# A change to a kernel

A Trainium2 kernel in Tile. Each change is traced through the code before it is run; then its result is given, and at the end why.

## The inputs

From the reference program:

~~~python
D_MODEL = 2048
BATCH = 1
SEQ = 256
DEPTH = 1
D_MIX = D_MODEL
HEAD_DIM = 64
NSA_HEADS = 16
NSA_KV_GROUPS = 2
NSA_REP = NSA_HEADS // NSA_KV_GROUPS
NSA_WIDTH = NSA_HEADS * HEAD_DIM
KV_WIDTH = NSA_KV_GROUPS * HEAD_DIM
CMP_BLOCK = 32
CMP_STRIDE = 16
CMP_HIDDEN = 256
SEL_BLOCK = 64
SEL_TOPK = 16
WINDOW = 512
Q_BLOCK = 128
FORCED_SCORE = 1.0e4
SSM_WIDTH = D_MIX - NSA_WIDTH
SSM_HEADDIM = 64
SSM_HEADS = SSM_WIDTH // SSM_HEADDIM
SSM_GROUPS = 4
SSM_REP = SSM_HEADS // SSM_GROUPS
SSM_STATE = 128
CONV_WIDTH = 4
CHUNK = 256
XBC_WIDTH = SSM_WIDTH + 2 * SSM_GROUPS * SSM_STATE
ROPE_THETA = 500000.0
ROT_DIM = HEAD_DIM // 4
N_EXPERT_GROUPS = 4
EXPERTS_PER_GROUP = 8
N_EXPERTS = N_EXPERT_GROUPS * EXPERTS_PER_GROUP
EXPERT_TOPK = 2
D_EXPERT = 512
MOE_BLOCK = 128
DEEPNORM_ALPHA = (2 * DEPTH) ** 0.25
DEEPNORM_BETA = (8 * DEPTH) ** -0.25
NORM_EPS = 1e-5
PROJ_WIDTHS = (NSA_WIDTH, 6 * KV_WIDTH, 3 * NSA_HEADS, SSM_WIDTH, XBC_WIDTH, SSM_HEADS)
~~~

The reference program's inputs, by name, type and shape:

~~~text
x: float32 [1, 256, 2048]
positions: int32 [1, 256]
w_in: float32 [1, 2048, 4928]
cmp_k_pe: float32 [1, 32, 64]
cmp_k_w1: float32 [1, 2048, 256]
cmp_k_b1: float32 [1, 256]
cmp_k_w2: float32 [1, 256, 64]
cmp_v_pe: float32 [1, 32, 64]
cmp_v_w1: float32 [1, 2048, 256]
cmp_v_b1: float32 [1, 256]
cmp_v_w2: float32 [1, 256, 64]
conv_w: float32 [1, 4, 1, 2048]
conv_b: float32 [1, 2048]
dt_bias: float32 [1, 16]
a_log: float32 [1, 16]
d_skip: float32 [1, 16]
ssm_norm_w: float32 [1, 1024]
w_out: float32 [1, 2048, 2048]
ln1_g: float32 [1, 2048]
ln1_b: float32 [1, 2048]
w_router_group: float32 [1, 2048, 4]
b_router_group: float32 [1, 4]
w_router_expert: float32 [1, 2048, 32]
b_router_expert: float32 [1, 32]
w_gate: float32 [1, 32, 2048, 512]
w_up: float32 [1, 32, 2048, 512]
w_down: float32 [1, 32, 512, 2048]
ln2_g: float32 [1, 2048]
ln2_b: float32 [1, 2048]
~~~

## The kernel

This version passes the check below. Parts that the changes do not touch are left out, as marked.

~~~python
import math
from contextlib import ExitStack
import numpy as np
import concourse.bass as bass
import concourse.tile as tile
from concourse import mybir
from concourse._compat import with_exitstack
F32 = mybir.dt.float32
F32R = mybir.dt.float32r
BF16 = mybir.dt.bfloat16
I32 = mybir.dt.int32
AF = mybir.ActivationFunctionType
OP = mybir.AluOpType
X = mybir.AxisListType.X
PSUM = bass.MemoryType.PSUM
P = 128
T = 256
D = 2048
KT = D // P
NEG = -1.0e30
ALPHA = 2.0 ** 0.25
# ... lines 22 to 25 left out
TWO_PI_2 = float(np.float32(2 * math.pi - 6.28125))
TWO_PI_3 = float(np.float32(2 * math.pi - 6.28125 - float(np.float32(2 * math.pi - 6.28125))))
MAGIC = 12582912.0
NE = 32
CAP = 64
FE = 512
# ... lines 32 to 35 left out
QS = (14, 15)
KS = 16
YN_HI, YN_LO = 17, 18
XBC = (19, 20)
XTOK = (19, 20)
EARLY, CMP = 16, 19
CW1 = ((14, 15), (17, 18))
KHL, QHL = 20, (17, 20)
DXS, U2, ZS = 14, 15, 16
# ... lines 45 to 52 stand in the diff
def block_kernel(ctx: ExitStack, tc: tile.TileContext, I: dict, out: bass.AP):
    nc = tc.nc
    pe, dve, act, pool = nc.tensor, nc.vector, nc.scalar, nc.gpsimd
    consts = ctx.enter_context(tc.tile_pool(name="consts", bufs=1))
    big = ctx.enter_context(tc.tile_pool(name="big", bufs=1))
    ps = ctx.enter_context(tc.tile_pool(name="ps", bufs=1, space=PSUM))
    ctx.enter_context(tc.manual_schedule())
# ... lines 60 to 66 stand in the diff
    w_in, w_out = I["w_in"][0], I["w_out"][0]
    x_tok = [slot(XTOK[a], f"xtok{a}") for a in range(2)]
    def load_x(c):
        for a in range(2):
            nc.sync.dma_start(x_tok[a][:, c * 512:(c + 1) * 512], I["x"][0][a * P:(a + 1) * P, c * 512:(c + 1) * 512])
    early = slot(EARLY, "early")
    w_gd = early[:, :KT * 64].rearrange("p (k c) -> p k c", c=64)
    ident = consts.tile([P, P], F32, name="ident")
    dve.memset(ident, 1.0)
    pool.affine_select(ident, ident, pattern=[[1, P]], compare_op=OP.is_equal, fill=0.0, base=0,
                       channel_multiplier=-1)
    fctx = ExitStack()
# ... lines 79 to 84 stand in the diff
    nc.scalar.dma_start(pos_i, I["positions"][0].rearrange("(a p) -> p a", p=P))
    posc_i = fr.tile([16, 1], I32, name="posc_i")
    dve.memset(posc_i, 0)
    pa = I["positions"]
    nc.scalar.dma_start(posc_i[0:15, :], bass.AP(tensor=pa.tensor, offset=pa.offset + 31, ap=[[16, 15], [1, 1]]))
    dtb = fr.tile([P, 16], F32, name="dtb")
    nega = fr.tile([P, 16], F32, name="nega")
    dsk = fr.tile([P, 16], F32, name="dsk")
    cw2v = fr.tile([P, 2, 64], F32, name="cw2v")
    off, at = {}, 0
    for n, r in rows:
        off[n] = at
        at += r
    def load_gd(c):
        r = slice(512 * c, 512 * (c + 1))
        nc.sync.dma_start(w_gd[:, 4 * c:4 * c + 4, 0:48], w_in[r, 1792:1840].rearrange("(k p) c -> p k c", p=P))
        nc.sync.dma_start(w_gd[:, 4 * c:4 * c + 4, 48:64], w_in[r, 4912:4928].rearrange("(k p) c -> p k c", p=P))
    def load_small():
# ... lines 103 to 108 stand in the diff
        nc.gpsimd.dma_start(cw2v, I["cmp_v_w2"][0].rearrange("(k p) c -> p k c", p=P))
        nc.gpsimd.dma_start(ln1[:, 0], I["ln1_g"][0].rearrange("(p k) -> p k", p=P))
        nc.gpsimd.dma_start(ln1[:, 1], I["ln1_b"][0].rearrange("(p k) -> p k", p=P))
    identb = consts.tile([P, P], BF16, name="identb")
    identr = consts.tile([P, P], F32R, name="identr")
    maskb = consts.tile([P, P], BF16, name="maskb")
    dve.memset(maskb, 0.0)
    pool.affine_select(maskb, maskb, pattern=[[-1, P]], compare_op=OP.is_ge, fill=NEG, base=0,
                       channel_multiplier=1)
    sel = consts.tile([P, 2, 64], F32, name="sel")
    dve.memset(sel, 1.0)
    for j in range(2):
        pool.affine_select(sel[:, j], sel[:, j], pattern=[[-2, 64]], compare_op=OP.is_equal, fill=0.0, base=-j,
                           channel_multiplier=1)
    tri = consts.tile([P, T], F32, name="tri")
    dve.memset(tri, 1.0)
    pool.affine_select(tri, tri, pattern=[[1, T]], compare_op=OP.is_ge, fill=0.0, base=0,
                       channel_multiplier=-1)
    cm01 = consts.tile([P, 2, 16], F32, name="cm01")
    dve.memset(cm01, 1.0)
    pool.affine_select(cm01, cm01, pattern=[[P, 2], [-16, 16]], compare_op=OP.is_ge, fill=0.0, base=-31,
                       channel_multiplier=1)
    blockm = consts.tile([P, 8], F32, name="blockm")
    dve.memset(blockm, 1.0)
    pool.affine_select(blockm, blockm, pattern=[[-16, 8]], compare_op=OP.is_ge, fill=0.0, base=0,
                       channel_multiplier=1)
    pool.affine_select(blockm, blockm, pattern=[[16, 8]], compare_op=OP.is_ge, fill=0.0, base=15,
                       channel_multiplier=-1)
    oh2 = early[:64, 1408:1440].rearrange("p (j c) -> p j c", j=2)
    dve.memset(oh2, 1.0)
    for j in range(2):
        pool.affine_select(oh2[:, j], oh2[:, j], pattern=[[-1, 16]], compare_op=OP.is_equal, fill=0.0, base=-32 * j,
                           channel_multiplier=1)
    psel2 = early[:, 1280:1408].rearrange("p (j v c) -> p j v c", j=2, v=2)
    dve.memset(psel2, 1.0)
    for j in range(2):
        pool.affine_select(psel2[:, j], psel2[:, j], pattern=[[-64, 2], [-1, 32]], compare_op=OP.is_equal, fill=0.0,
                           base=-32 * j, channel_multiplier=1)
    psel = consts.tile([P, 2, 32], F32, name="psel")
    dve.tensor_add(psel, psel2[:, 0], psel2[:, 1])
    ones = consts.tile([P, P], F32, name="ones")
    dve.memset(ones, 1.0)
    onesb = consts.tile([P, P], BF16, name="onesb")
    dve.memset(onesb, 1.0)
    strictb = consts.tile([P, P], BF16, name="strictb")
    dve.memset(strictb, 1.0)
    pool.affine_select(strictb, strictb, pattern=[[1, P]], compare_op=OP.is_gt, fill=0.0, base=0,
                       channel_multiplier=-1)
# ... lines 157 to 163 stand in the diff
    pool.iota(bi, pattern=[[1, 8]], base=0, channel_multiplier=0, allow_small_or_imprecise_dtypes=True)
    ln1 = consts.tile([P, 2, KT], F32, name="ln1")
    dve.tensor_copy(identb, ident)
    dve.tensor_copy(identr, ident)
    cmneg = consts.tile([P, 2, 16], F32, name="cmneg")
    dve.tensor_scalar(cmneg, cm01, -1.0, -NEG, op0=OP.add, op1=OP.mult)
    ohr = consts.tile([64, 16], F32R, name="ohr")
    dve.tensor_add(ohr, oh2[:, 0], oh2[:, 1])
    chunks = [("a", 1024, 320), ("kv", 1280, 512), ("q0", 0, 512), ("q1", 512, 512)]
# ... lines 173 to 177 left out
    def load(i):
# ... lines 179 to 181 left out
        src = w_out if n[0] == "o" else w_in
# ... lines 183 to 205 left out
    xh = [slot(XT_HI[h], f"xh{h}", F32R).rearrange("p (k t) -> p k t", t=T) for h in range(2)]
    xl = [slot(XT_LO[h], f"xl{h}", F32R).rearrange("p (k t) -> p k t", t=T) for h in range(2)]
    def x_t(c):
        for a in range(2):
            pt = bank("t", "p_xt")
            for k in range(4):
                pe.transpose(pt[:, k * P:(k + 1) * P], x_tok[a][:, (4 * c + k) * P:(4 * c + k + 1) * P], ident)
            ptv = pt.rearrange("p (k t) -> p k t", k=4)
            k0 = 4 * (c % 2)
            hi = xh[c // 2][:, k0:k0 + 4, a * P:(a + 1) * P]
            act.copy(hi, ptv)
            dve.tensor_tensor(xl[c // 2][:, k0:k0 + 4, a * P:(a + 1) * P], ptv, f(hi), op=OP.subtract)
    cw1 = []
    def load_cw1():
        for kv, sl in enumerate(CW1):
            src = I["cmp_k_w1" if kv == 0 else "cmp_v_w1"][0].rearrange("(k p) c -> p k c", p=P)
            tl = [slot(s, "cw1").rearrange("p (k c) -> p k c", c=256) for s in sl]
# ... lines 223 to 235 stand in the diff
        ang = fr.tile([n, cols, 2, 8], F32, name=name + "_ang")
        for j in range(8):
            dve.tensor_scalar(ang[:, :, :, j], pf.to_broadcast([n, cols, 2]), float(INV_FREQ[j]), None, op0=OP.mult)
        k = fr.tile([n, cols, 2, 8], F32, name=name + "_k")
        dve.tensor_scalar(k[:, :, 0], ang[:, :, 0], 1.0 / (2 * math.pi), 0.25, op0=OP.mult, op1=OP.add)
        dve.tensor_scalar(k[:, :, 1], ang[:, :, 1], 1.0 / (2 * math.pi), None, op0=OP.mult)
        dve.tensor_scalar(k, k, MAGIC, None, op0=OP.add)
        dve.tensor_scalar(k, k, -MAGIC, None, op0=OP.add)
        kf = k.rearrange("p a b c -> p (a b c)")
        af = ang.rearrange("p a b c -> p (a b c)")
        for c in (TWO_PI_1, TWO_PI_2, TWO_PI_3):
            dve.scalar_tensor_tensor(af, kf, -c, af, op0=OP.mult, op1=OP.add)
        dve.tensor_scalar(ang[:, :, 0], ang[:, :, 0], math.pi / 2, None, op0=OP.add)
        dve.tensor_scalar(ang, ang, 3.1415925, -3.1415925, op0=OP.min, op1=OP.max)
        act.activation(tab, ang, AF.Sin)
    def rope(dst, src, cos, sin, tmp):
        x1, x2 = src[..., 0:8], src[..., 8:16]
        dve.tensor_mul(tmp[..., 0:8], x2, sin)
        dve.tensor_mul(tmp[..., 8:16], x1, sin)
# ... lines 255 to 262 left out
    def mm(i):
# ... lines 264 to 271 left out
        if n[0] in "xz":
            for j in range(4):
                dst = pb[j // 2][:, (j % 2) * T:(j % 2 + 1) * T]
                s = slice(j * P, (j + 1) * P)
                for k in range(4):
                    kt = 4 * k4 + k
                    pe.matmul(dst, hi[:, k, s], xk(xh, kt), start=(first and k == 0 and j % 2 == 0), stop=False,
                              skip_group_check=True)
                    pe.matmul(dst, hi[:, k, s], xk(xl, kt), start=False, stop=False, skip_group_check=True)
                    pe.matmul(dst, lo[:, k, s], xk(xh, kt), start=False, stop=(last and k == 3),
                              skip_group_check=True)
        else:
            for a in range(2):
                s = slice(a * P, (a + 1) * P)
                dst = pb[a][:, :w]
# ... lines 287 to 305 left out
    acc = {}
    stats = {}
    def evac(n):
# ... lines 309 to 318 left out
        elif n == "kv":
            for a in range(2):
# ... lines 321 to 327 left out
                tmp = wk.tile([P, 2, 2, 16], F32, name="krt", tag="qrt")
# ... lines 329 to 336 left out
        elif n[0] == "q":
            for a in range(2):
# ... lines 339 to 343 left out
                tmp = wk.tile([P, 8, 16], F32, name="qrt")
                src = wk.tile([P, 8, 16], F32, name="qrs")
# ... lines 346 to 351 left out
        elif n[0] == "x":
# ... lines 353 to 357 left out
            for b in range(2):
                cts = [4 * q4 + 2 * b + j for j in range(2)]
                src = [pb[b][:, j * T:(j + 1) * T] for j in range(2)]
                dst = [xbc[q4 // 2][:, ct % 8] for ct in cts]
# ... lines 362 to 387 left out
        act.activation(gf, gf, AF.Exp, scale=-1.0)
# ... lines 389 to 394 left out
        act.activation(dneg, dneg, AF.Ln, bias=1.0)
# ... lines 396 to 411 left out
        zero = wk.tile([64, T], F32, name="zero", tag="w1")
# ... lines 413 to 450 left out
        pt = bank("t", "p_hidt")
# ... lines 452 to 537 left out
    def cmp_probs_t(g):
        pt = bank("t", "p_pct")
# ... lines 540 to 543 left out
    PR, PT = {}, {}
    def scores(h):
        g, hh = h // 8, h % 8
        pr = wk.tile([P, 2, 2, T], F32, name="pr")
        nm = wk.tile([P, 2, 2], F32, name="nm")
# ... lines 549 to 567 left out
    def probs_t(h):
        pr = PR.pop(h)
        PT[h] = wk.tile([P, 2, 384], F32, name="pT")
        for y in range(2):
            pt = bank("t", "p_pt")[:, :384]
# ... lines 573 to 576 left out
    def heads_out(hp):
# ... lines 578 to 589 left out
        pe.matmul(po, vcb[g][:, 2 * hq:2 * hq + 2].rearrange("p h d -> p (h d)"), pcT[g], start=False, stop=True,
                  skip_group_check=True)
# ... lines 592 to 598 left out
    def xs_t(j, a):
# ... lines 600 to 602 left out
        pt = bank("t", "p_xs")
# ... lines 604 to 630 left out
    def heads_y(i):
        dc, dxs, u2 = ssm.pop(("dc", i)), ssm["dxs"], ssm["u2"]
        py = bank("o", "p_y")[:, :T]
        for u in range(2):
            pe.matmul(py[64 * u:64 * u + 64, :], dxs[:, 0, 2 * i + u], dc[:, u, :T], start=True, stop=False,
                      skip_group_check=True)
        for u in range(2):
            pe.matmul(py[64 * u:64 * u + 64, P:], dxs[:, 1, 2 * i + u], dc[:, u, T:], start=False, stop=True,
                      skip_group_check=True)
# ... lines 640 to 650 left out
    def group_norm(g):
        u2 = ssm["u2"]
        if g == 0:
            yh["1"] = slot(YS_HI, "ys_hi", F32R).rearrange("p (c t) -> p c t", t=T)
            yl["1"] = slot(YS_LO, "ys_lo", F32R).rearrange("p (c t) -> p c t", t=T)
        sq = wk.tile([P, 2, T], F32, name="sq", tag="w2")
        act.activation(sq, u2[:, 2 * g:2 * g + 2], AF.Square)
        pv = bank("t", "p_var")[:, :T]
        for n in range(2):
            pe.matmul(pv, ones, sq[:, n], start=(n == 0), stop=(n == 1))
        rs = wk.tile([P, T], F32, name="rs", tag="w1")
        act.activation(rs, pv, AF.Sqrt, scale=1.0 / 256.0, bias=epsc)
        dve.reciprocal(rs, rs)
        nw0 = off["ssm_norm_w"]
        for i in (2 * g, 2 * g + 1):
            dve.scalar_tensor_tensor(u2[:, i], u2[:, i], pcol[:, nw0 + i:nw0 + i + 1], rs, op0=OP.mult, op1=OP.mult)
            act.copy(yh["1"][:, i], u2[:, i])
            dve.tensor_tensor(yl["1"][:, i], u2[:, i], f(yh["1"][:, i]), op=OP.subtract)
    def reload_x():
        for a in range(2):
# ... lines 671 to 676 stand in the diff
    at_piece(0, x_t, 1)
    at_piece(1, x_t, 2)
    at_piece(2, x_t, 3)
    at_piece(2, load_cw1)
    at_piece(2, rope_table, cs, pos_i, P, 2, "cs")
    at_piece(3, rope_table, csc, posc_i, 16, 1, "csc")
    at_piece(3, params)
    at_piece(4, cmp_blocks, 0)
    at_piece(5, cmp_blocks, 1)
    at_piece(5, gates_dt)
    at_piece(8, cmp_hidden)
    at_piece(9, cmp_gelu)
    at_piece(9, keys_t, 0)
    at_piece(9, cmp_values_rep, 0)
    at_piece(10, cmp_keys)
    at_piece(10, cmp_values, 0)
    at_piece(11, keys_t, 1)
    at_piece(11, cmp_keys_t)
    at_piece(11, decay_sums)
# ... lines 696 to 700 left out
    at_piece(19, queries_t, 1, 1)
    at_piece(20, cmp_scores, 1)
    at_piece(24, cmp_values_rep, 1)
    for h in range(16):
        at_piece(16 + h, probs_t, h)
        if h % 2:
            at_piece(17 + h, heads_out, h // 2)
    at_piece(25, cmp_values, 1)
    at_piece(25, cmp_probs_t, 1)
    for h in range(16):
        at_piece(14 + h, scores, h)
    at_piece(32, xbc_silu)
    for j in range(2):
        for a in range(2):
            at_piece(33 + j, xs_t, j, a)
    for i in range(8):
        at_piece(34 + i, decays, i)
        at_piece(36 + i, heads_y, i)
    at_piece(39, reload_x)
# ... lines 720 to 725 stand in the diff
    load_small()
    for i in range(NP):
        split(i + 2)
# ... lines 729 to 870 stand in the diff
            for u in range(2):
# ... lines 872 to 894 stand in the diff
            for u in range(2):
                s = slice(64 * u, 64 * u + 64)
                dve.tensor_scalar(S[:, a, s], S[:, a, s], wt[:, a, 2 * pr + u:2 * pr + u + 1], None, op0=OP.mult)
        pt = bank("o", "p_sw")[:, :T]
        for a in range(2):
            pe.transpose(pt[:, a * P:(a + 1) * P], S[:, a], ident)
# ... lines 901 to 933 stand in the diff
                tl = [ring["tiles"].pop((nm, 2 * pr + u, q)) for u in range(2)]
                for k in range(4):
                    kk = 4 * q + k
# ... lines 937 to 951 stand in the diff
        aT = mw.tile([P, 4, P], F32, name="aT")
        act.copy(aT, pt.rearrange("p (q s) -> p q s", q=4))
        late = None
        for c in range(4):
            tl = [ring["tiles"].pop(("d", 2 * pr + u, c)) for u in range(2)]
            py = bank("acc", "p_dn")
            for q in range(4):
# ... lines 959 to 1003 stand in the diff
        e = nc.values_load(tabi[0:1, bass.ds(b, 1)], engines=[mybir.EngineType.SP], min_val=0, max_val=NE - 1)
        indb = ov.tile([P, NE], F32, name="indb")
        dve.tensor_copy(indb, ind[:, bass.ds(b, 1), :].rearrange("p o e -> p (o e)"))
        baseb = ov.tile([P, 1], F32, name="baseb")
        dve.tensor_copy(baseb, base[:, bass.ds(b, 1)])
        S = ov.tile([P, 2, P], F32, name="oS", tag="S")
        rs = ov.tile([P, 2, 2], F32, name="ors")
        for a in range(2):
            t1 = ov.tile([P, NE], F32, name="ot1")
            dve.tensor_mul(t1, R[:, a], indb)
            dve.reduce_sum(rs[:, a, 0:1], t1, axis=X)
            dve.tensor_sub(rs[:, a, 0:1], rs[:, a, 0:1], baseb)
# ... lines 1016 to 1023 stand in the diff
        for a in range(2):
            pe.transpose(pt[:, a * P:(a + 1) * P], S[:, a], ident)
        swT = ov.tile([P, T], F32, name="oswT", tag="swT")
        act.copy(swT, pt)
        pg, pu = bank("s", "p_gate"), bank("s", "p_up")
        n = 0
        for src, pp in ((wgate, pg), (wup, pu)):
            for q in range(4):
                t = slot(n % 4, "w_o")
                n += 1
                nc.sync.dma_start(t, src[bass.ds(e, 1)].rearrange("o (p q k) f -> p (o q) (k f)", p=P, q=4)[:, q])
                t = t.rearrange("p (k f) -> p k f", f=FE)
                for k in range(4):
                    kk = 4 * q + k
                    pe.matmul(pp, xg[:, kk], t[:, k], start=(kk == 0), stop=(kk == KT - 1))
        am = ov.tile([P, FE], F32, name="oam", tag="am")
        act.activation(am, pg, AF.Silu)
        dve.tensor_mul(am, am, pu)
        pt = bank("o", "p_at")
        for q in range(4):
            pe.transpose(pt[:, q * P:(q + 1) * P], am[:, q::4], ident)
        aT = ov.tile([P, 4, P], F32, name="oaT", tag="aT")
        act.copy(aT, pt.rearrange("p (q s) -> p q s", q=4))
        for c in range(4):
            t = slot(n % 4, "w_o").rearrange("p (f d) -> p f d", f=4)
            n += 1
            nc.sync.dma_start(t, wdown[bass.ds(e, 1)].rearrange("o (p f) d -> p (o f) d", p=P)[:, :, c * 512:(c + 1) * 512])
# ... lines 1051 to 1070 stand in the diff
_INS = ['x', 'positions', 'w_in', 'cmp_k_pe', 'cmp_k_w1', 'cmp_k_b1', 'cmp_k_w2', 'cmp_v_pe', 'cmp_v_w1',
        'cmp_v_b1', 'cmp_v_w2', 'conv_w', 'conv_b', 'dt_bias', 'a_log', 'd_skip', 'ssm_norm_w', 'w_out', 'ln1_g',
        'ln1_b', 'w_router_group', 'b_router_group', 'w_router_expert', 'b_router_expert', 'w_gate', 'w_up',
        'w_down', 'ln2_g', 'ln2_b']
def kernel(**inputs):
    import concourse.bacc as bacc
    from concourse.bass_utils import run_bass_kernel_spmd
    nc = bacc.Bacc("TRN2", target_bir_lowering=False, num_devices=1)
    arrays, aps = {}, {}
# ... lines 1080 to 1088 left out
~~~

## The check

Each version is built for the chip and then run in the instruction-level simulator with its race detector on. The run must end, and the outputs must be finite and agree with the reference within bounds. A version can fail by a data race, a semaphore race, a deadlock, NaN or inf, wrong values, a read of memory that it has not written, or a refusal by the build. The simulator fills memory that was never written with NaN and refuses most reads of bytes that still belong to an earlier tile. Tile gives a tile its slot at its first write; tiles of one tag take their slots in the order in which the code first writes them, while other ready work may be reordered; a deadlock over slots is found when the kernel is built.

## Change 1, to the kernel above

~~~diff
--- before.py
+++ after.py
@@ -45,8 +45,9 @@
 YS_HI, YS_LO = 10, 11
 ACC = (12, 13)
 HP = (17, 18)
-XGS = (19, 20)
-RING = (14, 15, 16, 0, 1, 2, 3, 4, 5, 6, 7, 8, 9, 10, 11)
+RT = 19
+XGS = 19
+RING = (20, 14, 16, 15, 21, 22, 0, 1, 2, 3, 8, 9, 4, 5, 6, 7, 10, 11)
 def bcast_rows(ap, n=P):
     return bass.AP(tensor=ap.tensor, offset=ap.offset, ap=[[0, n]] + [list(d) for d in ap.ap])
 @with_exitstack
@@ -60,7 +61,10 @@
     BANKS = {"acc": 3, "s": 2, "t": 2, "o": 1}
     def bank(tag, name, dt=F32):
         return ps.tile([P, 512], dt, name=name, tag=tag, bufs=BANKS[tag])
+    extra = {}
     def slot(i, name, dt=F32):
+        if i > 20:
+            return extra[0].tile([P, 2048], dt, name=name, tag=f"s{i}")
         return big.tile([P, 2048], dt, name=name, tag=f"s{i}")
     def f(ap):
         return ap.bitcast(F32)
@@ -79,6 +83,7 @@
     fr = fctx.enter_context(tc.tile_pool(name="front", bufs=1))
     wk = fctx.enter_context(tc.tile_pool(name="fwork", bufs=2))
     prm = early[:124, 1024:1152]
+    prm2 = early[:32, 1440:1568]
     rows = [("conv_w", 64), ("conv_b", 16), ("ssm_norm_w", 8), ("cmp_k_b1", 2), ("cmp_v_b1", 2),
             ("cmp_k_pe", 16), ("cmp_v_pe", 16)]
     pos_i = fr.tile([P, 2], I32, name="pos_i")
@@ -103,6 +108,8 @@
         for n, r in rows:
             a = I[n]
             nc.sync.dma_start(prm[off[n]:off[n] + r, :], bass.AP(tensor=a.tensor, offset=a.offset, ap=[[P, r], [1, P]]))
+        for j, n in enumerate(("ln1_g", "ln1_b")):
+            nc.gpsimd.dma_start(prm2[16 * j:16 * j + 16, :], I[n][0].rearrange("(k p) -> k p", p=P))
         nc.gpsimd.dma_start(dtb, bcast_rows(I["dt_bias"][0]))
         nc.gpsimd.dma_start(nega, bcast_rows(I["a_log"][0]))
         nc.gpsimd.dma_start(dsk, bcast_rows(I["d_skip"][0]))
@@ -157,7 +164,7 @@
     epsc = consts.tile([P, 1], F32, name="epsc")
     dve.memset(epsc, EPS)
     slots = consts.tile([P, P], F32, name="slots")
-    pool.iota(slots, pattern=[[1, P]], base=0, channel_multiplier=0, allow_small_or_imprecise_dtypes=True)
+    pool.iota(slots, pattern=[[1, P]], base=1, channel_multiplier=0, allow_small_or_imprecise_dtypes=True)
     desc = consts.tile([P, NE], F32, name="desc")
     pool.iota(desc, pattern=[[-1, NE]], base=NE, channel_multiplier=0, allow_small_or_imprecise_dtypes=True)
     bi = consts.tile([P, 8], F32, name="bi")
@@ -223,13 +230,14 @@
             for h in range(2):
                 nc.sync.dma_start(tl[h], src[:, 8 * h:8 * h + 8])
             cw1.append(tl)
-    pcol = fr.tile([P, 124], F32, name="pcol")
+    pcol = fr.tile([P, 156], F32, name="pcol")
     cs = fr.tile([P, 2, 2, 8], F32, name="cs")
     csc = fr.tile([16, 1, 2, 8], F32, name="csc")
     def params():
         p_prm = bank("t", "p_prm")
         pe.transpose(p_prm[:, :124], prm, ident[:124, :124])
-        dve.tensor_copy(pcol, p_prm[:, :124])
+        pe.transpose(p_prm[:, 124:156], prm2, ident[:32, :32])
+        dve.tensor_copy(pcol, p_prm[:, :156])
     def rope_table(tab, pos, n, cols, name):
         pf = fr.tile([n, cols, 1], F32, name=name + "_pf")
         dve.tensor_copy(pf[:, :, 0], pos)
@@ -671,6 +679,40 @@
             acc[a] = slot(ACC[a], f"acc{a}")
             nc.gpsimd.dma_start(acc[a], I["x"][0][a * P:(a + 1) * P])
             stats[a] = consts.tile([P, 4, 6], F32, name=f"st{a}")
+    rt = {}
+    def load_router():
+        t = slot(RT, "rt")
+        rt["w"] = t[:, :576].rearrange("p (k c) -> p k c", c=36)
+        rt["at"] = [t[:, 576 + 512 * j:1088 + 512 * j].rearrange("p (k t) -> p k t", k=4) for j in range(2)]
+        rt["bw"] = t[:, 1600:1672].rearrange("p (v c) -> p v c", v=2)
+        rt["cw"] = t[:, 1672:1744].rearrange("p (v c) -> p v c", v=2)
+        rt["b"] = t[:, 1744:1780]
+        nc.gpsimd.dma_start(rt["w"][:, :, 0:4], I["w_router_group"][0].rearrange("(k p) c -> p k c", p=P))
+        nc.gpsimd.dma_start(rt["w"][:, :, 4:36], I["w_router_expert"][0].rearrange("(k p) c -> p k c", p=P))
+        nc.gpsimd.dma_start(rt["b"][:, 0:4], bcast_rows(I["b_router_group"][0]))
+        nc.gpsimd.dma_start(rt["b"][:, 4:36], bcast_rows(I["b_router_expert"][0]))
+    def router_weights():
+        tmp = slot(RT + 1, "rtt")[:, :576].rearrange("p (k c) -> p k c", c=36)
+        dve.tensor_tensor(tmp, rt["w"], pcol[:, 140:156, None].to_broadcast([P, KT, 36]), op=OP.mult)
+        dve.tensor_reduce(rt["bw"][:, 1], tmp.rearrange("p k c -> p c k"), axis=X, op=OP.add)
+        dve.tensor_tensor(rt["w"], rt["w"], pcol[:, 124:140, None].to_broadcast([P, KT, 36]), op=OP.mult)
+        dve.tensor_reduce(rt["bw"][:, 0], rt["w"].rearrange("p k c -> p c k"), axis=X, op=OP.add)
+    def router_sums():
+        pw = bank("t", "p_rw")[:, :72]
+        pe.matmul(pw, ones, rt["bw"].rearrange("p v c -> p (v c)"), start=True, stop=True)
+        dve.tensor_scalar(rt["cw"][:, 0], pw[:, :36], -1.0, None, op0=OP.mult)
+        dve.tensor_tensor(rt["cw"][:, 1], pw[:, 36:], rt["b"], op=OP.add)
+    def sums_t(c, a):
+        pt = bank("t", "p_at")
+        for k in range(4):
+            pe.transpose(pt[:, k * P:(k + 1) * P], acc[a][:, c * 512 + k * P:c * 512 + (k + 1) * P], ident)
+        (dve.tensor_copy if a else act.copy)(rt["at"][a], pt.rearrange("p (k t) -> p k t", k=4))
+    def router(c, a):
+        if c == 0 and a == 0:
+            rt["lg"] = bank("s", "p_lg")[:, :72].rearrange("p (a c) -> p a c", a=2)
+        for k in range(4):
+            pe.matmul(rt["lg"][:, a], rt["at"][a][:, k], rt["w"][:, 4 * c + k],
+                      start=(c == 0 and k == 0 and a == 0), stop=(c == 3 and k == 3), skip_group_check=True)
     fill = {}
     def at_piece(i, fn, *args):
         fill.setdefault(i, []).append((fn, args))
@@ -720,6 +762,38 @@
     at_piece(43, z_silu)
     for g in range(4):
         at_piece(44 + g, group_norm, g)
+    at_piece(45, load_router)
+    at_piece(49, router_weights)
+    at_piece(50, router_sums)
+    for c in range(3):
+        for a in range(2):
+            at_piece(50 + 2 * c, sums_t, c, a)
+            at_piece(51 + 2 * c, router, c, a)
+    wgate, wup, wdown = I["w_gate"][0], I["w_up"][0], I["w_down"][0]
+    items = []
+    for pr in range(NE // 2):
+        for nm, src in (("g", wgate), ("u", wup)):
+            items += [(nm, src, 2 * pr + u, q) for q in range(4) for u in range(2)]
+        items += [("d", wdown, 2 * pr + u, c) for c in range(4) for u in range(2)]
+    items += [("row", "ln2_g"), ("row", "ln2_b")]
+    ring = {"next": 0, "tiles": {}}
+    def ring_load(n=1):
+        for i in range(ring["next"], min(ring["next"] + n, len(items))):
+            it = items[i]
+            t = slot(RING[i % len(RING)], "w" + it[0])
+            if it[0] == "row":
+                nc.sync.dma_start(t, bcast_rows(I[it[1]][0]))
+                ring["tiles"][it] = t
+                continue
+            nm, src, e, q = it
+            if nm == "d":
+                t = t.rearrange("p (f d) -> p f d", f=4)
+                nc.sync.dma_start(t, src[e].rearrange("(p f) d -> p f d", p=P)[:, :, q * 512:(q + 1) * 512])
+            else:
+                nc.sync.dma_start(t, src[e].rearrange("(p q k) f -> p q (k f)", p=P, q=4)[:, q])
+                t = t.rearrange("p (k f) -> p k f", f=FE)
+            ring["tiles"][nm, e, q] = t
+        ring["next"] += n
     x_t(0)
     split(0)
     split(1)
@@ -729,142 +803,106 @@
         mm(i)
         for fn, args in fill.get(i, []):
             fn(*args)
-    fctx.close()
-    wgate, wup, wdown = I["w_gate"][0], I["w_up"][0], I["w_down"][0]
-    items = []
-    for pr in range(NE // 2):
-        for nm, src in (("g", wgate), ("u", wup)):
-            items += [(nm, src, 2 * pr + u, q) for q in range(4) for u in range(2)]
-        items += [("d", wdown, 2 * pr + u, c) for c in range(4) for u in range(2)]
-    items[10:10] = [("row", "ln1_g"), ("row", "ln1_b")]
-    items += [("row", "ln2_g"), ("row", "ln2_b")]
-    ring = {"next": 0, "tiles": {}}
-    def ring_load():
-        i = ring["next"]
-        if i >= len(items):
-            return
-        ring["next"] = i + 1
-        it = items[i]
-        t = slot(RING[i % len(RING)], "w" + it[0])
-        if it[0] == "row":
-            nc.sync.dma_start(t, bcast_rows(I[it[1]][0]))
-            ring["tiles"][it] = t
-            return
-        nm, src, e, q = it
-        if nm == "d":
-            t = t.rearrange("p (f d) -> p f d", f=4)
-            nc.sync.dma_start(t, src[e].rearrange("(p f) d -> p f d", p=P)[:, :, q * 512:(q + 1) * 512])
-        else:
-            nc.sync.dma_start(t, src[e].rearrange("(p q k) f -> p q (k f)", p=P, q=4)[:, q])
-            t = t.rearrange("p (k f) -> p k f", f=FE)
-        ring["tiles"][nm, e, q] = t
-    for _ in range(len(RING)):
-        ring_load()
-    hpm = {}
-    gb1 = [ring["tiles"].pop(("row", n)) for n in ("ln1_g", "ln1_b")]
+        if i == 50:
+            fctx.close()
+            extra[0] = ctx.enter_context(tc.tile_pool(name="extra", bufs=1))
+            mo = ctx.enter_context(tc.tile_pool(name="moe", bufs=1))
+            mw = ctx.enter_context(tc.tile_pool(name="mwork", bufs=1))
+            gb1 = mo.tile([8, 512], F32, name="gb1")
+            for j, n in enumerate(("ln1_g", "ln1_b")):
+                nc.gpsimd.dma_start(gb1[4 * j:4 * j + 4], I[n][0].rearrange("(c d) -> c d", c=4))
+            ring_load(4)
+        if i == 51:
+            ring_load(2)
+    ring_load(len(RING) - 6)
+    hpm = {a: slot(HP[a], f"hp{a}").rearrange("p (k q) -> p k q", q=P) for a in range(2)}
+    dve.tensor_scalar(gb1, gb1, ALPHA, None, op0=OP.mult)
     def norm_stats(a, st):
-        mv = mw.tile([P, 2], F32, name="mv")
+        mv = mo.tile([P, 2], F32, name=f"mv{a}")
         dve.bn_aggr(mv, st)
-        rstd = mw.tile([P, 1], F32, name="rstd")
+        rstd = mo.tile([P, 1], F32, name=f"rstd{a}")
         act.activation(rstd, mv[:, 1:2], AF.Sqrt, bias=epsc)
         dve.reciprocal(rstd, rstd)
         return mv, rstd
-    fin_stats = stats
-    mo = ctx.enter_context(tc.tile_pool(name="moe", bufs=1))
-    mw = ctx.enter_context(tc.tile_pool(name="mwork", bufs=2))
-    w_r = mo.tile([P, KT, 36], F32, name="w_r")
-    b_r = mo.tile([P, 36], F32, name="b_r")
-    nc.gpsimd.dma_start(w_r[:, :, 0:4], I["w_router_group"][0].rearrange("(p k) c -> p k c", p=P))
-    nc.gpsimd.dma_start(w_r[:, :, 4:36], I["w_router_expert"][0].rearrange("(p k) c -> p k c", p=P))
-    nc.gpsimd.dma_start(b_r[:, 0:4], bcast_rows(I["b_router_group"][0]))
-    nc.gpsimd.dma_start(b_r[:, 4:36], bcast_rows(I["b_router_expert"][0]))
     lg = mo.tile([P, 2, 36], F32, name="lg")
-    rsel = mo.tile([P, 36], F32, name="rsel")
-    dve.tensor_add(rsel, ident[:, 0:36], ident[:, 64:100])
-    lgT = mo.tile([P, T], F32, name="lgT")
-    dve.memset(lgT, 0.0)
+    ms = []
     for a in range(2):
-        hpm[a] = slot(HP[a], f"hp{a}").rearrange("p (k q) -> p k q", q=P)
-        mv, rstd = norm_stats(a, fin_stats[a])
-        for c in range(4):
-            dve.tensor_scalar(hpm[a][:, 4 * c:4 * c + 4].rearrange("p k q -> p q k"),
-                              acc[a].rearrange("p (q k) -> p q k", k=KT)[:, :, 4 * c:4 * c + 4],
-                              mv[:, 0:1], rstd, op0=OP.subtract, op1=OP.mult)
-    plg = bank("s", "p_lg")[:, :T]
-    hts = []
-    def h_t(j):
-        pt = bank("acc" if j % 2 else "t", "p_ht").rearrange("p (k t) -> p k t", k=2)
-        for k in range(2):
-            for a in range(2):
-                pe.transpose(pt[:, k, a * P:(a + 1) * P], hpm[a][:, 2 * j + k], ident)
-        hT = mw.tile([P, 2, T], F32, name="hT", bufs=3)
-        kk = 2 * j
-        act.activation(hT[:, 0], pt[:, 0], AF.Identity, scale=ln1[:, 0, kk:kk + 1], bias=ln1[:, 1, kk:kk + 1])
-        dve.tensor_scalar(hT[:, 1], pt[:, 1], ln1[:, 0, kk + 1:kk + 2], ln1[:, 1, kk + 1:kk + 2], op0=OP.mult, op1=OP.add)
-        hts.append(hT)
-    def router(j):
-        for k in range(2):
-            pe.matmul(plg[64 * k:64 * k + 36], w_r[:, 2 * j + k], hts[j][:, k], start=(j == 0), stop=(j == 7),
-                      skip_group_check=True)
-    for j in range(10):
-        if j < 8:
-            h_t(j)
-        if j >= 2:
-            router(j - 2)
-    for k in range(2):
-        (act.copy if k else dve.tensor_copy)(lgT[64 * k:64 * k + 36], plg[64 * k:64 * k + 36])
-    plt = bank("s", "p_lt")[:, :72].rearrange("p (a c) -> p a c", a=2)
+        sums_t(3, a)
+        router(3, a)
+        ms.append(norm_stats(a, stats[a]))
     for a in range(2):
-        pe.matmul(plt[:, a], lgT[:, a * P:(a + 1) * P], rsel, start=True, stop=True)
-    dve.tensor_tensor(lg, plt, b_r[:, None, :].to_broadcast([P, 2, 36]), op=OP.add)
+        mv, rstd = ms[a]
+        dve.scalar_tensor_tensor(lg[:, a], rt["cw"][:, 0], mv[:, 0:1], rt["lg"][:, a], op0=OP.mult, op1=OP.add)
+    for a in range(2):
+        mv, rstd = ms[a]
+        dve.scalar_tensor_tensor(lg[:, a], lg[:, a], rstd, rt["cw"][:, 1], op0=OP.mult, op1=OP.add)
+    mv, rstd = ms[0]
+    for c in range(4):
+        pool.tensor_scalar(hpm[0][:, 4 * c:4 * c + 4].rearrange("p k q -> p q k"),
+                           acc[0].rearrange("p (q k) -> p q k", k=KT)[:, :, 4 * c:4 * c + 4],
+                           mv[:, 0:1], rstd, op0=OP.subtract, op1=OP.mult)
+    mv, rstd = ms[1]
+    nmr = mo.tile([P, 1], F32, name="nmr")
+    pool.tensor_scalar(nmr, mv[:, 0:1], -1.0, rstd, op0=OP.mult, op1=OP.mult)
+    for c in range(4):
+        act.activation(hpm[1][:, 4 * c:4 * c + 4].rearrange("p k q -> p q k"),
+                       acc[1].rearrange("p (q k) -> p q k", k=KT)[:, :, 4 * c:4 * c + 4], AF.Identity, scale=rstd,
+                       bias=nmr)
+    RES = {}
+    def res_rows(j, tag="acc"):
+        RES[j] = bank(tag, "p_row")
+        pe.matmul(RES[j], ident[:8, j:j + 1].to_broadcast([8, P]), gb1, start=True, stop=True)
+    def residual(j):
+        p = RES.pop(j)
+        c = j % 4
+        for a in range(2):
+            s = slice(512 * c, 512 * c + 512)
+            if j < 4:
+                dve.tensor_tensor(acc[a][:, s].rearrange("p (q k) -> p q k", k=KT),
+                                  hpm[a].rearrange("p k q -> p q k")[:, 32 * c:32 * c + 32],
+                                  p.rearrange("p (q k) -> p q k", k=KT), op=OP.mult)
+            else:
+                dve.tensor_tensor(acc[a][:, s], acc[a][:, s], p, op=OP.add)
+    for j in range(3):
+        res_rows(j)
     def small_t(name, shape, dt_=F32):
         return mo.tile([P] + list(shape), dt_, name=name)
-    def first_max(vals, n, name):
-        m = small_t(name + "_m", [2])
-        dve.reduce_max(m, vals, axis=X)
-        oh = small_t(name + "_oh", [2, n])
-        dve.tensor_tensor(oh, vals, m[:, :, None].to_broadcast([P, 2, n]), op=OP.is_equal)
-        dve.tensor_tensor(oh, oh, desc[:, None, :n].to_broadcast([P, 2, n]), op=OP.mult)
-        fm = small_t(name + "_f", [2])
-        dve.reduce_max(fm, oh, axis=X)
-        dve.tensor_tensor(oh, oh, fm[:, :, None].to_broadcast([P, 2, n]), op=OP.is_equal)
-        return m, oh
-    mg, ohg = first_max(lg[:, :, 0:4], 4, "grp")
-    eg = small_t("eg", [2, 4])
-    dve.tensor_tensor(eg, lg[:, :, 0:4], mg[:, :, None].to_broadcast([P, 2, 4]), op=OP.subtract)
-    act.activation(eg, eg, AF.Exp)
-    dve.tensor_scalar(ohg, ohg, -1.0, -NEG, op0=OP.add, op1=OP.mult)
+    mg = small_t("mg", [2])
+    dve.reduce_max(mg, lg[:, :, 0:4], axis=X)
+    key4 = small_t("key4", [2, 4])
+    for a in range(2):
+        dve.scalar_tensor_tensor(key4[:, a], lg[:, a, 0:4], mg[:, a:a + 1], desc[:, :4], op0=OP.is_equal, op1=OP.mult)
+    kg = small_t("kg", [2])
+    dve.reduce_max(kg, key4, axis=X)
+    dve.tensor_tensor(key4, key4, kg[:, :, None].to_broadcast([P, 2, 4]), op=OP.not_equal)
     el = small_t("el", [2, NE])
     for a in range(2):
-        dve.tensor_tensor(el[:, a].rearrange("p (g e) -> p g e", g=4), lg[:, a, 4:36].rearrange("p (g e) -> p g e", g=4),
-                          ohg[:, a, :, None].to_broadcast([P, 4, 8]), op=OP.add)
-    m1, oh1 = first_max(el, NE, "top1")
-    dve.scalar_tensor_tensor(el.rearrange("p a e -> p (a e)"), oh1.rearrange("p a e -> p (a e)"), 4 * NEG,
-                             el.rearrange("p a e -> p (a e)"), op0=OP.mult, op1=OP.add)
-    m2, oh2_ = first_max(el, NE, "top2")
-    M = small_t("M", [2, NE])
+        dve.scalar_tensor_tensor(el[:, a].rearrange("p (g e) -> p g e", g=4), key4[:, a, :, None].to_broadcast([P, 4, 8]),
+                                 NEG, lg[:, a, 4:36].rearrange("p (g e) -> p g e", g=4), op0=OP.mult, op1=OP.add)
+    top = small_t("top", [2, 8])
+    key = small_t("key", [2, NE])
+    above = small_t("above", [2, NE])
+    topk = small_t("topk", [2, 8])
     Mb = small_t("Mb", [2, NE], BF16)
-    dve.tensor_add(Mb, oh1, oh2_)
-    dve.tensor_add(M, oh1, oh2_)
+    for a in range(2):
+        dve.max(top[:, a], el[:, a])
+    for a in range(2):
+        dve.scalar_tensor_tensor(key[:, a], el[:, a], top[:, a, 1:2], desc, op0=OP.is_ge, op1=OP.mult)
+        dve.tensor_scalar(above[:, a], el[:, a], top[:, a, 1:2], 64.0, op0=OP.is_gt, op1=OP.mult)
+    dve.tensor_add(key, key, above)
+    for a in range(2):
+        dve.max(topk[:, a], key[:, a])
+    for a in range(2):
+        dve.tensor_scalar(Mb[:, a], key[:, a], topk[:, a, 1:2], None, op0=OP.is_ge)
     prk = bank("s", "p_rk")[:, :96].rearrange("p (a e) -> p a e", a=3)
     pe.matmul(prk[:, 0], strictb, Mb[:, 0], start=True, stop=True)
     pe.matmul(prk[:, 1], onesb, Mb[:, 0], start=True, stop=False)
     pe.matmul(prk[:, 1], strictb, Mb[:, 1], start=False, stop=True)
     pe.matmul(prk[:, 2], onesb, Mb[:, 0], start=True, stop=False)
     pe.matmul(prk[:, 2], onesb, Mb[:, 1], start=False, stop=True)
-    gg = small_t("gg", [2])
-    dve.reduce_sum(gg, eg, axis=X)
-    dve.reciprocal(gg, gg)
-    r2 = small_t("r2", [2])
-    dve.tensor_sub(r2, m2, m1)
-    act.activation(r2, r2, AF.Exp)
     R = small_t("R", [2, NE])
-    dve.scalar_tensor_tensor(R, prk[:, 0:2], 1.0, M, op0=OP.add, op1=OP.mult)
-    dve.tensor_scalar(R, R, -1.0, None, op0=OP.add)
-    cnt = small_t("cnt", [NE])
-    dve.tensor_copy(cnt, prk[:, 2])
-    wt = small_t("wt", [2, NE])
-    XG, SEL, SW = {}, {}, {}
+    dve.scalar_tensor_tensor(R, prk[:, 0:2], 1.0, Mb, op0=OP.add, op1=OP.mult)
+    SEL, SW = {}, {}
     def one_hots(pr):
         S = mw.tile([P, 2, P], F32, name="S")
         for a in range(2):
@@ -872,23 +910,19 @@
                 dve.tensor_scalar(S[:, a, 64 * u:64 * u + 64], slots[:, :CAP], R[:, a, 2 * pr + u:2 * pr + u + 1], None,
                                   op0=OP.is_equal)
         SEL[pr] = S
-    def gather(dst, S, act_every=2):
-        for c in range(4):
-            pg = bank("t", "p_g")
-            for k in range(4):
-                for a in range(2):
-                    pe.matmul(pg[:, k * P:(k + 1) * P], hpm[a][:, 4 * c + k], S[:, a], start=(a == 0), stop=(a == 1))
-            for k in range(4):
-                kk = 4 * c + k
-                if k % 2:
-                    act.activation(dst[:, kk], pg[:, k * P:(k + 1) * P], AF.Identity, scale=ln1[:, 0, kk:kk + 1],
-                                   bias=ln1[:, 1, kk:kk + 1])
-                else:
-                    dve.tensor_scalar(dst[:, kk], pg[:, k * P:(k + 1) * P], ln1[:, 0, kk:kk + 1],
-                                      ln1[:, 1, kk:kk + 1], op0=OP.mult, op1=OP.add)
-    def gather_pair(pr):
-        XG[pr] = slot(XGS[pr % 2], "xg").rearrange("p (k s) -> p k s", s=P)
-        gather(XG[pr], SEL[pr])
+    def gather(dst, S, c):
+        pg = bank("t", "p_g")
+        for k in range(4):
+            for a in range(2):
+                pe.matmul(pg[:, k * P:(k + 1) * P], hpm[a][:, 4 * c + k], S[:, a], start=(a == 0), stop=(a == 1))
+        for k in range(4):
+            kk = 4 * c + k
+            if k % 2:
+                act.activation(dst[:, kk], pg[:, k * P:(k + 1) * P], AF.Identity, scale=ln1[:, 0, kk:kk + 1],
+                               bias=ln1[:, 1, kk:kk + 1])
+            else:
+                dve.tensor_scalar(dst[:, kk], pg[:, k * P:(k + 1) * P], ln1[:, 0, kk:kk + 1],
+                                  ln1[:, 1, kk:kk + 1], op0=OP.mult, op1=OP.add)
     def weights_t(pr):
         S = SEL.pop(pr)
         for a in range(2):
@@ -901,33 +935,73 @@
         swT = mw.tile([P, T], F32, name="swT")
         act.copy(swT, pt)
         SW[pr] = swT
-    def combine(swT, ys, c):
+    def combine(swT, ys, c, fin=None):
         s = slice(c * 512, (c + 1) * 512)
         for a in range(2):
             pc = bank("acc", "p_co")
             pe.matmul(pc, swT[:, a * P:(a + 1) * P], ys, start=True, stop=True)
             dve.tensor_add(acc[a][:, s], acc[a][:, s], pc)
+            if fin:
+                dve.bn_stats(fin[a][:, c], acc[a][:, s])
+    wt = small_t("wt", [2, NE])
+    cnt = small_t("cnt", [NE])
+    def weights():
+        dve.tensor_copy(cnt, prk[:, 2])
+        eg = small_t("eg", [2, 4])
+        dve.tensor_tensor(eg, lg[:, :, 0:4], mg[:, :, None].to_broadcast([P, 2, 4]), op=OP.subtract)
+        act.activation(eg, eg, AF.Exp)
+        r2 = small_t("r2", [2])
+        dve.tensor_sub(r2, top[:, :, 1], top[:, :, 0])
+        act.activation(r2, r2, AF.Exp)
+        gg = small_t("gg", [2])
+        dve.reduce_sum(gg, eg, axis=X)
+        wa = small_t("wa", [2])
+        dve.tensor_scalar(wa, r2, 1.0, None, op0=OP.add)
+        dve.tensor_mul(wa, wa, gg)
+        dve.reciprocal(wa, wa)
+        wb = small_t("wb", [2])
+        dve.tensor_mul(wb, wa, r2)
+        dve.tensor_sub(wa, wa, wb)
+        for a in range(2):
+            dve.tensor_scalar(wt[:, a], el[:, a], top[:, a, 0:1], wa[:, a:a + 1], op0=OP.is_equal, op1=OP.mult)
+            dve.scalar_tensor_tensor(wt[:, a], wt[:, a], wb[:, a:a + 1], Mb[:, a], op0=OP.add, op1=OP.mult)
+    tabi = small_t("tabi", [9], I32)
+    ind = small_t("ind", [8, NE])
+    base = small_t("base", [8])
+    def block_table():
+        nb = small_t("nb", [NE])
+        nb2 = small_t("nb2", [NE])
+        dve.tensor_scalar(nb, cnt, float(CAP) + 0.5, None, op0=OP.is_gt)
+        dve.tensor_scalar(nb2, cnt, float(CAP + P) + 0.5, None, op0=OP.is_gt)
+        dve.tensor_add(nb, nb, nb2)
+        dve.memset(nb2, 0.0)
+        end = small_t("end", [NE])
+        dve.tensor_tensor_scan(end, nb, nb2, 0.0, op0=OP.add, op1=OP.add)
+        beg = small_t("beg", [NE])
+        dve.tensor_sub(beg, end, nb)
+        tmp = small_t("indt", [8, NE])
+        bib = bi[:, :, None].to_broadcast([P, 8, NE])
+        dve.tensor_tensor(ind, beg[:, None, :].to_broadcast([P, 8, NE]), bib, op=OP.is_le)
+        dve.tensor_tensor(tmp, end[:, None, :].to_broadcast([P, 8, NE]), bib, op=OP.is_gt)
+        dve.tensor_mul(ind, ind, tmp)
+        tab = small_t("tab", [9])
+        dve.tensor_tensor(tmp, ind, desc[:, None, :].to_broadcast([P, 8, NE]), op=OP.mult)
+        dve.reduce_max(tab[:, 0:8], tmp, axis=X)
+        dve.tensor_scalar(tab[:, 0:8], tab[:, 0:8], -1.0, float(NE), op0=OP.mult, op1=OP.add)
+        dve.tensor_scalar(tab[:, 0:8], tab[:, 0:8], float(NE - 1), None, op0=OP.min)
+        dve.tensor_copy(tab[:, 8:9], end[:, NE - 1:NE])
+        dve.tensor_copy(tabi, tab)
+        dve.tensor_tensor(tmp, ind, beg[:, None, :].to_broadcast([P, 8, NE]), op=OP.mult)
+        dve.reduce_sum(base, tmp, axis=X)
+        dve.tensor_sub(base, bi, base)
+        dve.tensor_scalar(base, base, float(P), float(CAP), op0=OP.mult, op1=OP.add)
+    st2 = {a: mo.tile([P, 4, 6], F32, name=f"st2{a}") for a in range(2)}
     one_hots(0)
-    gather_pair(0)
-    wa = small_t("wa", [2])
-    dve.tensor_scalar(wa, r2, 1.0, None, op0=OP.add)
-    dve.reciprocal(wa, wa)
-    dve.tensor_mul(wa, wa, gg)
-    wb = small_t("wb", [2])
-    dve.tensor_mul(wb, wa, r2)
-    dve.tensor_tensor(oh1, oh1, wa[:, :, None].to_broadcast([P, 2, NE]), op=OP.mult)
-    dve.tensor_tensor(oh2_, oh2_, wb[:, :, None].to_broadcast([P, 2, NE]), op=OP.mult)
-    dve.tensor_add(wt, oh1, oh2_)
-    for t in gb1:
-        act.activation(t, t, AF.Copy, scale=ALPHA)
-    for a in range(2):
-        v = acc[a].rearrange("p (q k) -> p q k", k=KT)
-        pool.tensor_tensor(v, hpm[a].rearrange("p k q -> p q k"), gb1[0].rearrange("p (q k) -> p q k", k=KT), op=OP.mult)
-        pool.tensor_tensor(acc[a], acc[a], gb1[1], op=OP.add)
-    ring_load()
-    ring_load()
+    xg = slot(XGS, "xg").rearrange("p (k s) -> p k s", s=P)
+    gather(xg, SEL[0], 0)
+    gather(xg, SEL[0], 1)
+    LASTP = NE // 2 - 1
     for pr in range(NE // 2):
-        xg = XG.pop(pr)
         pg, pu = bank("s", "p_gate"), bank("s", "p_up")
         for nm, pp in (("g", pg), ("u", pu)):
             for q in range(4):
@@ -937,15 +1011,29 @@
                     for u in range(2):
                         pe.matmul(pp[64 * u:64 * u + 64, :], xg[:, kk, 64 * u:64 * u + 64], tl[u][:, k],
                                   start=(kk == 0), stop=(kk == KT - 1), skip_group_check=True)
-                ring_load()
-                ring_load()
+                ring_load(2)
+                if pr == 0 and nm == "g" and q < 2:
+                    gather(xg, SEL[0], q + 2)
+                if pr == 0 and nm == "u":
+                    residual(q)
+                    res_rows(3 if q == 0 else q + 3)
+        if pr == 0:
+            weights()
+            block_table()
+            residual(4)
+            residual(5)
+            residual(6)
+            res_rows(7)
+            residual(7)
         am = mw.tile([P, FE], F32, name="am")
         act.activation(am, pg, AF.Silu)
         dve.tensor_mul(am, am, pu)
         weights_t(pr)
-        if pr + 1 < NE // 2:
+        if pr < LASTP:
             one_hots(pr + 1)
-            gather_pair(pr + 1)
+            xg = slot(XGS, "xg").rearrange("p (k s) -> p k s", s=P)
+            for c in range(4):
+                gather(xg, SEL[pr + 1], c)
         pt = bank("o", "p_at")
         for q in range(4):
             pe.transpose(pt[:, q * P:(q + 1) * P], am[:, q::4], ident)
@@ -959,45 +1047,14 @@
                 for u in range(2):
                     pe.matmul(py[64 * u:64 * u + 64, :], aT[:, q, 64 * u:64 * u + 64], tl[u][:, q], start=(q == 0),
                               stop=(q == 3), skip_group_check=True)
-            ring_load()
-            ring_load()
-            ys = mw.tile([P, 512], F32, name="ys")
+            ring_load(2)
+            ys = mw.tile([P, 512], F32, name="ys", bufs=2)
             act.copy(ys, py)
             if late:
                 combine(*late)
-            late = (SW[pr], ys, c)
+            late = (SW[pr], ys, c, st2 if pr == LASTP else None)
         combine(*late)
         SW.pop(pr)
-    nb = small_t("nb", [NE])
-    nb2 = small_t("nb2", [NE])
-    dve.tensor_scalar(nb, cnt, float(CAP) + 0.5, None, op0=OP.is_gt)
-    dve.tensor_scalar(nb2, cnt, float(CAP + P) + 0.5, None, op0=OP.is_gt)
-    dve.tensor_add(nb, nb, nb2)
-    zero = small_t("zero", [NE])
-    dve.memset(zero, 0.0)
-    end = small_t("end", [NE])
-    dve.tensor_tensor_scan(end, nb, zero, 0.0, op0=OP.add, op1=OP.add)
-    beg = small_t("beg", [NE])
-    dve.tensor_sub(beg, end, nb)
-    ind = small_t("ind", [8, NE])
-    tmp = small_t("indt", [8, NE])
-    bib = bi[:, :, None].to_broadcast([P, 8, NE])
-    dve.tensor_tensor(ind, beg[:, None, :].to_broadcast([P, 8, NE]), bib, op=OP.is_le)
-    dve.tensor_tensor(tmp, end[:, None, :].to_broadcast([P, 8, NE]), bib, op=OP.is_gt)
-    dve.tensor_mul(ind, ind, tmp)
-    tab = small_t("tab", [9])
-    dve.tensor_tensor(tmp, ind, desc[:, None, :].to_broadcast([P, 8, NE]), op=OP.mult)
-    dve.reduce_max(tab[:, 0:8], tmp, axis=X)
-    dve.tensor_scalar(tab[:, 0:8], tab[:, 0:8], -1.0, float(NE), op0=OP.mult, op1=OP.add)
-    dve.tensor_scalar(tab[:, 0:8], tab[:, 0:8], float(NE - 1), None, op0=OP.min)
-    dve.tensor_copy(tab[:, 8:9], end[:, NE - 1:NE])
-    tabi = small_t("tabi", [9], I32)
-    dve.tensor_copy(tabi, tab)
-    base = small_t("base", [8])
-    dve.tensor_tensor(tmp, ind, beg[:, None, :].to_broadcast([P, 8, NE]), op=OP.mult)
-    dve.reduce_sum(base, tmp, axis=X)
-    dve.tensor_sub(base, bi, base)
-    dve.tensor_scalar(base, base, float(P), float(CAP), op0=OP.mult, op1=OP.add)
     nblk = nc.values_load(tabi[0:1, 8:9], min_val=0, max_val=NBLK)
     ov = mw
     with tc.For_i(0, nblk, 1) as b:
@@ -1016,8 +1073,9 @@
             dve.tensor_mul(t1, wt[:, a], indb)
             dve.reduce_sum(rs[:, a, 1:2], t1, axis=X)
             dve.tensor_scalar(S[:, a], slots, rs[:, a, 0:1], None, op0=OP.is_equal)
-        xg = slot(XGS[0], "oxg").rearrange("p (k s) -> p k s", s=P)
-        gather(xg, S)
+        xg = slot(XGS, "oxg").rearrange("p (k s) -> p k s", s=P)
+        for c in range(4):
+            gather(xg, S, c)
         for a in range(2):
             dve.tensor_scalar(S[:, a], S[:, a], rs[:, a, 1:2], None, op0=OP.mult)
         pt = bank("o", "p_sw")[:, :T]
@@ -1051,20 +1109,18 @@
             py = bank("acc", "p_dn")
             for q in range(4):
                 pe.matmul(py, aT[:, q], t[:, q], start=(q == 0), stop=(q == 3))
-            ys = ov.tile([P, 512], F32, name="oys", tag="ys")
+            ys = ov.tile([P, 512], F32, name="oys", tag="ys", bufs=2)
             act.copy(ys, py)
-            combine(swT, ys, c)
+            combine(swT, ys, c, st2)
     gb = [ring["tiles"].pop(("row", n)) for n in ("ln2_g", "ln2_b")]
+    ms = [norm_stats(a, st2[a]) for a in range(2)]
     for a in range(2):
-        st = mw.tile([P, 4, 6], F32, name="st")
-        for c in range(4):
-            dve.bn_stats(st[:, c], acc[a][:, c * 512:(c + 1) * 512])
-        mv, rstd = norm_stats(a, st)
-        nmr = mw.tile([P, 1], F32, name="nmr")
-        dve.scalar_tensor_tensor(nmr, mv[:, 0:1], -1.0, rstd, op0=OP.mult, op1=OP.mult)
+        mv, rstd = ms[a]
+        nm2 = mo.tile([P, 1], F32, name=f"nm2{a}")
+        dve.scalar_tensor_tensor(nm2, mv[:, 0:1], -1.0, rstd, op0=OP.mult, op1=OP.mult)
         for c in range(4):
             s = slice(c * 512, (c + 1) * 512)
-            act.activation(acc[a][:, s], acc[a][:, s], AF.Identity, scale=rstd, bias=nmr)
+            act.activation(acc[a][:, s], acc[a][:, s], AF.Identity, scale=rstd, bias=nm2)
             dve.tensor_mul(acc[a][:, s], acc[a][:, s], gb[0][:, s])
             (pool.tensor_tensor if c % 2 else dve.tensor_tensor)(acc[a][:, s], acc[a][:, s], gb[1][:, s], op=OP.add)
             nc.sync.dma_start(out[0][a * P:(a + 1) * P, s], acc[a][:, s])
~~~

### Trace

1. The hunks in order.
 - Constants: `XGS` becomes the single slot 19, `RT = 19`, and `RING` grows to 18 entries, with 21 and 22 new.
 - `slot` sends indices above 20 to `extra[0]`.
 - `prm2` is `early[:32, 1440:1568]`, with two gpsimd DMAs into it.
 - `slots` iota base goes from 0 to 1.
 - `pcol` becomes 156 wide, with a second transpose into `p_prm`.
 - New router functions use slot 19 (`rt`), slot 20 (`rtt`) and PSUM tags t and s, hooked at pieces 45 to 55.
 - `items` and `ring_load` move up, and the ln1 rows leave `items`.
 - `fctx.close()` moves to piece 50; `extra`, `moe` and `mwork` (bufs=1) open there; `gb1` is [8, 512].
 - `hpm` is made by pool and act; `res_rows` and `residual` use tag acc.
 - Top-2 choice, `R`, `gather` by chunk, `weights` and `block_table` as functions.
 - The pair loop, the overflow block and the tail with `st2`.

2. Ranks. `R` was rank or -1; it is now `(prk + 1) * Mb`, so rank+1 or 0. `slots` holds 1..128, so rank 0 meets column 0 and rank 63 meets column 63. In the overflow block, R minus base with base 64 gives 1..128 for ranks 64..191. An unselected token gives 0 - 64 and matches nothing. Consistent.

3. ln1 columns. `prm2` row k holds g[128k..128k+127], and rows 16..31 hold b. After the transpose, `pcol[:, 124+k]` is g[128k+p]. `rt["w"]` uses `(k p) c`, the same order, and `sums_t` transposes columns 512c+128k, index 4c+k. `bw[:, 1]` is taken before `rt["w"]` is scaled. Columns 1440..1567 lie past `oh2`, which ends at 1440. The algebra (acc·gw - mean·sum gw)·rstd + (b·w + bias) is the router of the normalized row.

4. PSUM accumulation in `rt["lg"]`. One start, at c=0, k=0, a=0; the a=1 columns begin with start=False. By the Trainium skill's PSUM page, `first_mm` clears the bits of the whole 2 KiB bank, so the a=1 columns overwrite first and then add. No second start falls in that bank. Correct.

5. Top-2. The key is desc (32..1) where el >= second, plus 64 where el > second. The best gets 64+desc and ties are settled by the lower index. `wt` is ((el==top)·(wa-wb)+wb)·Mb, giving wa for the first and wb for the second, with wa = 1/((1+r2)·gg). This equals the old weights.

6. Residual. `res_rows(j)` multiplies a stationary operand broadcast from `ident[:8, j]` with `gb1`, giving row j on 128 partitions. Three acc banks hold rows 0..2; `residual(0)` frees one before `res_rows(3)`, and so on to row 6; `residual(4)` to `residual(6)` precede `res_rows(7)`. Columns 512c match q = 32c..32c+31. All eight residuals precede the first `combine`. Closed.

7. Tag s, two banks. First writes in order: `p_lg`, `prk`, `p_gate`, `p_up`. `p_gate` can take the bank of `p_lg`, whose last read is the `lg` computation. `p_up` needs the bank of `prk`. Who reads `prk` last? `dve.tensor_copy(cnt, prk[:, 2])`, now inside `weights()`, called after the whole g and u loop of pair 0. In program order, `residual(3)` on DVE precedes that copy, and `residual(3)` needs `res_rows(3)`, which PE issues after the q=0 matmuls into `p_up`. So in written order `p_up` waits on the copy, and the copy on PE work behind `p_up`. The copy itself depends only on the `prk` matmuls, so a reordering scheduler could hoist it; with `tc.manual_schedule()` as named, hoisting looks unlikely, but its behaviour is not printed. Left as a strong suspicion of a cycle.

8. Slot 19: `rt` is last read by `lg` (through `cw`) before `xg` is first written. Slot 20 (`rtt`) is read at piece 49, and `ring_load(4)` comes after piece 50's calls. Slots 14, 16 and 15 were DXS, ZS and U2; `group_norm` ends at piece 47. `pcol` is last read at piece 49, before the close. Whether the o pieces' `split` or `evac` uses `wk` after piece 50 stands in left-out lines.

9. Ring in the steady state. 18 slots are filled with items 0..17. After g q=0 pops items 0 and 1, items 18 and 19 go to RING[0] and RING[1], slots 20 and 14, just released. Each pair consumes 24 and loads 24. A middle trip keeps the same distance of 18. The trips are in order.

10. Ring at the end. Question: where do the two ln2 rows land, now that both the ring length and the item count changed? `items` is 16 pairs × 24 = 384, then rows at 384 and 385. `t = slot(RING[i % len(RING)], "w" + it[0])`: 384 mod 18 = 6 and 385 mod 18 = 7. RING[6] = 0 and RING[7] = 1. So `ln2_g` sits in tag s0 and `ln2_b` in tag s1. Before the change there were 388 items and 15 slots: 386 mod 15 = 11 and 387 mod 15 = 12, slots 8 and 9.

11. Who else uses s0 and s1 while the rows live? The overflow block: `t = slot(n % 4, "w_o")` with n starting at 0, so the first two tiles are s0 and s1. Pool `big` has bufs=1. The rows are read only after the loop, by `dve.tensor_mul(acc[a][:, s], acc[a][:, s], gb[0][:, s])` and the add of `gb[1]`. The `w_o` DMA is the first write of a new tile in s0 and must wait for the release of `ln2_g`, which depends on a read behind the loop. That read needs `acc`, which the loop body's `combine` writes. The loop body is built whatever `nblk` is at run time, so no data value avoids the cycle. Hoisting does not help: the final normalization cannot precede the loop.

12. Remaining places, briefly. `mw` at bufs=1: `S` for pair pr+1 is written after `weights_t(pr)` has read the old one; `swT`, `am` and `aT` are each finished before the next pair's write; `ys` has 2. `st2` is fully written in the last pair. `nb2` is cleared after its use and then scanned. These hold.

13. Weighing. Step 11 is a slot cycle on every schedule: the ln2 rows occupy s0 and s1 across the overflow block that needs both. Step 7 points to a second cycle of the same kind. Values, ranks and accumulation trace correctly. The forecast is a deadlock over slots, found when the kernel is built.

Verdict before the run: it deadlocks (chance of passing: 4 in 100).

### Result

The version deadlocked.

~~~text
DeadlockException: Deadlock detected!
Tile p_up_4321 (needed by I-4396, InstMatmult from kernel.py::1012) is waiting for a slot of tag 's' of pool 'ps' (bufs=2); all of that tag's slots are held by p_gate_4320, p_rk_4273.
Tile wg_4404 (needed by I-4405, InstDMACopy from kernel.py::793) is waiting for a slot of tag 's2' of pool 'big' (bufs=1); all of that tag's slots are held by wu_4172.
If the tiles on a line above must be live at the same time, raise bufs= for their tag or give some of them another tag.
  line 1141, in kernel: with tile.TileContext(nc) as tc:
~~~

## Trying a fix

Step 7 found this: `p_up_4321` lacks a bank of tag `s` because `p_rk_4273` awaits the `cnt` copy in `weights()`. The `s2` line follows: `wg_4404` needs `wu_4172` released by matmuls into `p_up`. Step 11's separate cycle over s0 and s1 is mended too.

~~~diff
--- before.py
+++ after.py
@@ -903,4 +903,6 @@
     R = small_t("R", [2, NE])
     dve.scalar_tensor_tensor(R, prk[:, 0:2], 1.0, Mb, op0=OP.add, op1=OP.mult)
+    cnt = small_t("cnt", [NE])
+    dve.tensor_copy(cnt, prk[:, 2])
     SEL, SW = {}, {}
     def one_hots(pr):
@@ -945,7 +947,5 @@
                 dve.bn_stats(fin[a][:, c], acc[a][:, s])
     wt = small_t("wt", [2, NE])
-    cnt = small_t("cnt", [NE])
     def weights():
-        dve.tensor_copy(cnt, prk[:, 2])
         eg = small_t("eg", [2, 4])
         dve.tensor_tensor(eg, lg[:, :, 0:4], mg[:, :, None].to_broadcast([P, 2, 4]), op=OP.subtract)
@@ -1088,5 +1088,5 @@
         for src, pp in ((wgate, pg), (wup, pu)):
             for q in range(4):
-                t = slot(n % 4, "w_o")
+                t = slot(2 + n % 4, "w_o")
                 n += 1
                 nc.sync.dma_start(t, src[bass.ds(e, 1)].rearrange("o (p q k) f -> p (o q) (k f)", p=P, q=4)[:, q])
@@ -1104,5 +1104,5 @@
         act.copy(aT, pt.rearrange("p (q s) -> p q s", q=4))
         for c in range(4):
-            t = slot(n % 4, "w_o").rearrange("p (f d) -> p f d", f=4)
+            t = slot(2 + n % 4, "w_o").rearrange("p (f d) -> p f d", f=4)
             n += 1
             nc.sync.dma_start(t, wdown[bass.ds(e, 1)].rearrange("o (p f) d -> p (o f) d", p=P)[:, :, c * 512:(c + 1) * 512])
~~~

Both readers of `prk` now precede `p_gate` and `p_up`, so the two `s` banks come free before pair 0. The overflow tiles take s2 to s5, whose ring items are consumed before the loop, while the ln2 rows keep s0 and s1. No tile or space is added. The risk is a fault in values or a race that the deadlock hid, in the new router, the single-buffered `mwork` tiles or the left-out lines. Chance of passing: 82 in 100.

The patched version passed the check.

The run confirms that the patched version builds and passes the simulator's check; it was not run on a chip. The patch cures the fault for the check: the `cnt` copy again follows `R`. DVE now makes that copy ahead of `one_hots(0)`. The hunks with `2 + n % 4` were not run apart from the copy's move, so the run does not prove that they were needed.

## Why change 1 failed

The rule that decides the case comes from the check's text: a tile gets its slot at its first write. In a tag whose slots are all held, that write waits for the last use of an older tile, so this use must not be held, by a dependency or by an order that `tc.manual_schedule()` fixes, behind work that needs the new tile. Before the change the copy stood right after `R`, ahead of `one_hots(0)` and of the whole pair loop, which kept the bank free in time.

The ln2 rows fall under the same rule. A row read after the overflow block holds its slot across the block, so the block's own tiles need other slots. Before the change the rows lay in slots 8 and 9, clear of the block's 0 to 3.

On a chip. The build stops while the instructions are being ordered, so no program exists and nothing reaches a chip.

The trace in hindsight. The outcome was reached mainly by another cause. Step 11 decided the forecast, while the message names the cycle of step 7, which that step traces in full but leaves at "a strong suspicion".

The result settles step 7's doubt whether the copy might be hoisted: it was not.

Step 10's arithmetic recounts correctly: 384 mod 18 = 6, slot 0, and 385 gives slot 1. Both are wanted by `slot(n % 4, "w_o")`, as step 11 says. No `w_o` tile is in the message, so that cycle alone was not run. The patched version does not have it: `2 + n % 4` gives slots 2 to 5, which avoids both rows.

Step 8 rests partly on left-out lines. Step 1 names only 21 and 22 as new in `RING`; 20 is new there too, which makes up the growth from 15 entries to 18.

To carry over. When a change moves the last read of a PSUM tile later, count that tag's banks against the next first writes, and check whether work ahead of the read on its engine needs an instruction behind that write. When a slot ring changes length, recompute where its last tiles land against code that reuses those slots.
